# A change to a kernel

A Trainium2 kernel in raw Bass. Each change is traced through the code before it is run; then its result is given, and at the end why.

## The inputs

From the reference program:

~~~python
D_MODEL = 1024
BATCH = 1
SEQ = 128
DEPTH = 2
DEC_BATCH = 1
DEC_SEQ = 256
PAST_LEN = 128
GRID_W = 64
N_ATTN_LAYERS = (DEPTH + 1) // 2
N_FOURIER_LAYERS = DEPTH // 2
HEAD_DIM = 64
ATTN_WIDTH = D_MODEL // 2
N_HEADS = ATTN_WIDTH // HEAD_DIM
N_KV_HEADS = N_HEADS // 4
KV_GROUPS = N_HEADS // N_KV_HEADS
KV_WIDTH = N_KV_HEADS * HEAD_DIM
WINDOW = 128
Q_BLOCK = 128
POOL_WINDOWS = (2, 4, 8, 16)
POOL_GROUPS = len(POOL_WINDOWS)
POOL_WIDTH = D_MODEL // 2
POOL_GROUP_DIM = POOL_WIDTH // POOL_GROUPS
MIX_IN_A = ATTN_WIDTH + 2 * KV_WIDTH + POOL_WIDTH
MIX_OUT_A = ATTN_WIDTH + POOL_WIDTH
FOURIER_GROUPS = 4
FOURIER_WIDTH = D_MODEL
FOURIER_GROUP_DIM = FOURIER_WIDTH // FOURIER_GROUPS
N_EXPERT_GROUPS = 4
EXPERTS_PER_GROUP = 4
N_EXPERTS = N_EXPERT_GROUPS * EXPERTS_PER_GROUP
TOP_K = 2
D_EXPERT = D_MODEL // 2
ROPE_THETA = 10000.0
EPS = 1e-6
NEG = -1e30
kernel_name = "hybrid_dit_window_pool_fourier_hmoe_step"
~~~

The reference program's inputs, by name, type and shape:

~~~text
x_prompt: float32 [1, 128, 1024]
x_sample: float32 [1, 256, 1024]
cache_k: float32 [1, 1, 128, 2, 64]
cache_v: float32 [1, 1, 128, 2, 64]
c: float32 [1, 1024]
c_ctx: float32 [1024]
ada_w: float32 [2, 1024, 6144]
ada_b: float32 [2, 6144]
norm_mix: float32 [2, 1024]
norm_ffn: float32 [2, 1024]
a_w_in: float32 [1, 1024, 1280]
a_q_norm: float32 [1, 64]
a_k_norm: float32 [1, 64]
a_sink: float32 [1, 8]
pool_w: float32 [1, 4, 128, 128]
pool_scale: float32 [1, 512]
a_w_out: float32 [1, 1024, 1024]
f_w_in: float32 [1, 1024, 1024]
f_w_out: float32 [1, 1024, 1024]
router_g_w: float32 [2, 1024, 4]
router_g_b: float32 [2, 4]
router_e_w: float32 [2, 1024, 16]
router_e_b: float32 [2, 16]
moe_w1: float32 [2, 16, 1024, 512]
moe_w3: float32 [2, 16, 1024, 512]
moe_w2: float32 [2, 16, 512, 1024]
~~~

## The kernel

This version passes the check below. Parts that the changes do not touch are left out, as marked.

~~~python
from contextlib import ExitStack
import concourse.bass as bass
from concourse import mybir
import numpy as np
F32 = mybir.dt.float32
F32R = mybir.dt.float32r
BF16 = mybir.dt.bfloat16
I32 = mybir.dt.int32
ALU = mybir.AluOpType
ACT = mybir.ActivationFunctionType
AX = mybir.AxisListType
P = 128
D = 1024
KT = D // P
L = 2
SEQ = 128
DEC = 256
TOK = SEQ + DEC
NT = TOK // P
# ... lines 20 to 30 left out
NE = 16
NG = 4
EPG = 4
DE = 512
FC = DE // P
FG = 4
FD = D // FG
HALF = 512
BLK = 64
PAIRS = 2 * TOK
NPAIR = NE // 2
QUAD = 4 * BLK
NQUAD = NE // 4
NOV = (PAIRS - NE) // BLK
# ... lines 45 to 49 left out
NS = 6
SLOT = KT * HALF
ADA_C = 6 * D // HALF
W_IN_COLS = [256, 512, 512]
ADA = [(0, n) for n in range(10)] + [(1, n) for n in (0, 1, 2, 3, 6, 7, 8, 9)] + [(0, 10), (0, 11)] + \
      [(1, n) for n in (4, 5, 10, 11)]
GATE_CHUNKS = (4, 5, 10, 11)
MIX_GATE = [ADA.index((l, 4)) for l in range(L)]
LAST_GATE = [ADA.index((l, 10)) for l in range(L)]
# ... lines 59 to 144 left out
        self.banks, self.at, self.filled = banks, 0, 0
        self.emptied = {"act": 0, "dve": 0}
        self.last = {}
        self.of = {}
    def fill(self, key, who, bank=None):
# ... lines 150 to 153 left out
        before = None
        if bank in self.last:
# ... lines 156 to 158 left out
        self.of[key] = [bank, self.filled, who, None, before]
        self.last[bank] = key
# ... lines 161 to 163 left out
        self.of[key][3] = self.emptied[who]
    def add(self, key, who, bank=None):
        self.fill(key, who, bank)
        self.empty(key)
    def all_free(self):
        self.at = 0
        self.last = {}
def plan():
# ... lines 172 to 187 left out
    def norm(s, *tiles, step=t.add):
        for t_ in tiles:
            for q in range(2):
                step(("norm", s, t_, q), "dve" if q else "act")
    def project(l):
        for hh in range(2):
            for i in range(NT):
                t.add(("out", l, hh, i), "dve")
                if (hh, i) == (1, 1):
# ... lines 197 to 209 stand in the diff
        tokens(l, 2)
        ada_product(n + 1)
        ada_read(n)
        t.add(("rank", l), "dve")
        ada_read(n + 1)
    t.add("rows", "dve")
# ... lines 216 to 219 left out
    norm(0, 0, 1, step=t.fill)
# ... lines 221 to 297 left out
def build(nc, x_prompt, x_sample, cache_k, cache_v, ada_w,
# ... lines 299 to 301 left out
    turn, marks = plan()
# ... lines 303 to 324 left out
    R_MIX, R_FFN, R_CCTX, R_C, R_PS = 0, L * KT, 2 * L * KT, 2 * L * KT + KT, 2 * L * KT + 2 * KT
# ... lines 326 to 328 left out
    with ctx:
        slab_at = (nc.sbuf_base + 31) // 32 * 32
        slab = (nc.sbuf_usable_end - slab_at) // 32 * 32 - 64
        ctx.enter_context(nc.sbuf_tensor("slab", [P, slab // 4], F32))
        start, end = {}, [slab_at]
        def sb(name, shape, dt=F32):
            start[name] = end[0]
            n = int(np.prod(shape[1:])) * (2 if dt == BF16 else 4)
            end[0] += (n + 31) // 32 * 32
            assert end[0] <= slab_at + slab, (name, end[0] - slab_at - slab)
            return nc.alloc_sbuf_tensor_at(name, shape, dt, offset=start[name])
        def sb_over(name, shape, dt, of, skip=0):
            return nc.alloc_sbuf_tensor_at(name, shape, dt, offset=start[of] + 4 * skip)
        def sem(name):
            return ctx.enter_context(nc.semaphore(name))
        ring = sb("ring", [P, NS, SLOT])
# ... lines 345 to 348 left out
        gate_b = sb("gate_b", [P, 2, D])
        special = sb("special", [P, max(N_ATT, N_FOUR)])
        cst = sb("cst", [P, N_CONST])
        before_bf, ones_bf = (sb(f"{k}_bf", [P, P], BF16)[:, :] for k in ("before", "ones"))
# ... lines 353 to 412 left out
        aT = zone(2 * FC * BLK).rearrange("p (u k s) -> p u k s", u=2, k=FC)
        CT = zone(NT * QUAD).rearrange("p (t s) -> p t s", t=NT)
        weighted_rows = zone(TOK)
        lrow = weighted_rows
        S12 = special[:, 0:2 * NT * QUAD].rearrange("p (a t s) -> p a t s", a=2, t=NT)
        assert at <= 7424
        gated_rows = xT[:, 1].rearrange("p k s -> p (k s)")[:, 0:D]
        h_low = sb_over("h_low", [P, NT, D], F32R, "h")
        assert 2 * NT * QUAD + 2 * D <= N_ATT
        h_high = [sb_over(f"h_high{t}", [P, D], F32R, "special", 2 * NT * QUAD + t * D) for t in range(2)]
        h_high.append(sb("h_high2", [P, D], F32R))
        assert start["ckT_in"] == start["pool_ws"] + 4 * NPG * P and start["cv"] == start["ckT_in"] + 4 * KVW
        Sel = sb_over("Sel", [P, NT, QUAD], F32R, "pool_ws")
        acc = T[:, :, :].rearrange("p k n -> p (k n)").rearrange("p (t n) -> p t n", t=NT)
        scratch = special[:, 0:D]
# ... lines 428 to 446 left out
        G12 = rtile(2, NT)
        c12 = rtile(2, NT)
# ... lines 449 to 454 left out
        plan_i = sb("plan_i", [P, NOV + 1], I32)
        ys = sb("ys", [P, 2, D], F32R)
        Cs = sb("Cs", [P, 2, TOK], F32R)
        row_weight = sb("row_weight", [P, 2])
        def con(name, n=None):
            a, w = CONST[name]
            return cst[:, a:a + w]
# ... lines 462 to 467 left out
        ident = con("ident")
        banks = [ctx.enter_context(nc.psum_tensor(f"bank{i}", [P, HALF], F32)) for i in range(8)]
        psU, psT = banks[0:2]
        psC = psU
# ... lines 472 to 478 stand in the diff
        x_in = [sem(f"x_in{t}") for t in range(NT)]
        special_in = sem("special_in")
        full = sem("full")
        act_emptied = sem("act_emptied")
        dve_emptied = sem("dve_emptied")
        emptied = {"act": act_emptied, "dve": dve_emptied}
# ... lines 485 to 491 stand in the diff
        qk_squares = sem("qk_squares")
        qk_sums = sem("qk_sums")
        qk_rms_ready = sem("qk_rms_ready")
        qk_ready = sem("qk_ready")
        kv_out_ready = sem("kv_out_ready")
        p_max = sem("p_max")
# ... lines 498 to 500 left out
        x_ready = sem("x_ready")
# ... lines 502 to 504 left out
        plan_ready = sem("plan_ready")
        middle_out_done = sem("middle_out_done")
        sums_ready = sem("sums_ready")
        late_half = sem("late_half")
# ... lines 509 to 526 left out
        pairs = [{k: sem(f"{k}_{l}") for k in steps} for l in range(L)]
        overs = [{k: sem(f"over_{k}_{l}") for k in steps + ("weights", "done")} for l in range(L)]
        block = ctx.enter_context(nc.Block())
        def last_use(n):
            for l in range(L):
                q = n - n_exp[l]
                if 0 <= q < 3 * NE:
# ... lines 534 to 540 stand in the diff
            for first, keys in ((N_WIN, [("z", c, NT - 1) for c in range(len(W_IN_COLS))]),
                                (N_WOUT, [("out", 0, c, NT - 1) for c in range(2)]),
                                (N_FIN, [("uT", 4 * c + 3) for c in range(2)]),
                                (N_FOUT, [("out", 1, c, NT - 1) for c in range(2)])):
                if first <= n < first + len(keys):
                    return full, turn[keys[n - first]][1]
        def read_turn(n):
            return turn[("gate", n, 1) if ADA[n][1] in GATE_CHUNKS else ("adaT", n)]
        def stage_bank(key, e):
            bank, n, who, k, before = turn[key]
            taken[who] += 1
            assert k == taken[who], "an engine empties its banks in the plan's order"
            e.wait_ge(full, n)
            return banks[bank]
# ... lines 555 to 560 left out
        def _(sp):
            def weights(n, src):
                if n >= NS:
                    sp.wait_ge(*last_use(n - NS))
                sp.dma_start(ring[:, n % NS, 0:src.shape[1]], src).then_inc(arrived[n % NS], 16)
# ... lines 566 to 589 left out
            for l in range(L):
# ... lines 591 to 594 left out
                def expert(e, k, w):
                    n = n0 + k
                    sp.dma_start(ring[:, n % NS, :], w[l, bass.ds(e, 1), :, :].rearrange("a p n -> p (a n)"))\
                      .then_inc(arrived[n % NS], 16)
                items = [(0, moe_w1), (0, moe_w3), (1, moe_w1), (1, moe_w3), (0, moe_w2), (1, moe_w2)]
# ... lines 600 to 626 stand in the diff
                sp.dma_start(dst, x[:, i, :]).then_inc(out_done, 16)
            sp.wait_ge(out_done, 16 * NT)
            sp.wait_ge(kv_out_done, 32)
        @block.gpsimd
        def _(gp):
            gp.memset(router_w[:, :, :, :], 0.0)
            gp.memset(cond[:, :, :], 0.0).then_inc(zeroed, 1)
            gp.wait_ge(kv_out_ready, 1)
# ... lines 635 to 643 stand in the diff
        @block.scalar
        def _(act):
            act.dma_start(x[:, 0, :], x_prompt[0]).then_inc(x_in[0], 16)
            def emptied_inc(ins):
                ins.then_inc(act_emptied, 1)
# ... lines 649 to 677 left out
            def affine(s, t):
# ... lines 679 to 682 left out
                for k in range(4):
                    last = act.activation(T[:, k, t * P:(t + 1) * P], b[:, k * P:(k + 1) * P], ACT.Identity,
                                          scale=mcol[:, l, 3 * f + 1, k, c:c + 1], bias=mcol[:, l, 3 * f, k, c:c + 1])
                emptied_inc(last)
            def norm_ffn_act(l):
# ... lines 688 to 690 left out
                affine(s, 0)
# ... lines 692 to 698 stand in the diff
                mx, nmx, den, es = stats(i, half)
# ... lines 700 to 771 left out
            ada_product(16)
# ... lines 773 to 783 stand in the diff
                    act.activation(up_s[:, u, :], psU[:, :], ACT.Copy).then_inc(s["up_out"], 1)
                def silu(s, e):
                    act.wait_ge(s["mid_full"], e + 1)
                    mid = psT[:, :].rearrange("p (k s) -> p k s", k=FC)
                    act.activation(sil, mid[:, :, 0:BLK], ACT.Silu).then_inc(s["silu_out"], 1)
# ... lines 789 to 792 left out
                def down_high(s, p, b, w):
                    act.wait_ge(s["down_full"], p + 1)
                    act.wait_ge(s["comb_out"], p + 1)
                    for hh in range(2):
                        last = act.activation(ys[0:w, 0, HALF * hh:HALF * (hh + 1)], psD[hh][0:w, :], ACT.Copy,
                                              scale=row_weight[0:w, b:b + 1])
                    last.then_inc(s["down_high"], 1)
                def pair(p, b):
                    for u in range(2):
# ... lines 802 to 815 stand in the diff
                    with act.Fori(0, NOV) as j:
                        with act.If(j < blocks):
                            up_copy(overs[l], j, 0)
# ... lines 819 to 824 stand in the diff
                    ada_product(20)
# ... lines 826 to 851 left out
                    stage_bank("fM", act)
# ... lines 853 to 863 stand in the diff
                act.wait_ge(g_shifted, 2 * l + 2)
                act.activation(eg, dg, ACT.Exp)
                act.activation(ee, de, ACT.Exp).then_inc(g_exp, 1)
                ada_read(n + 1)
                moe(l)
                if l == 0:
                    act.wait_ge(sums_ready, 1)
                    act.dma_start(special[:, 0:N_FOUR], four_const).then_inc(special_in, 16)
        @block.vector
        def _(dve):
            def settle():
                dve.drain()
            def emptied_inc(ins):
                ins.then_inc(dve_emptied, 1)
            def bc(ap, *shape):
                return ap.to_broadcast([P, *shape])
            def norm(s, t):
                dve.wait_ge(rms_ready, NT * s + t + 1)
                dve.reciprocal(stat[:, 0, t:t + 1], stat[:, 1, t:t + 1])
                settle()
                dve.tensor_scalar(h[:, t, :], x[:, t, :], stat[:, 0, t:t + 1], None, ALU.mult).then_inc(normed, 1)
# ... lines 885 to 893 left out
            def ada_read(n):
# ... lines 895 to 901 left out
                if cc in (3, 9):
# ... lines 903 to 911 left out
                    dve.scalar_tensor_tensor(sc, sc, 1.0, gain, ALU.add, ALU.mult).then_inc(affine_ready, 1)
                    settle()
# ... lines 914 to 919 stand in the diff
                    for i in range(NT):
                        b = stage_bank(("out", l, hh, i), dve)
                        cs = slice(HALF * hh, HALF * (hh + 1))
                        n = NT * hh + i
                        gated = scratch[:, HALF * (n % 2):HALF * (n % 2 + 1)]
# ... lines 925 to 927 left out
                        if hh == 1:
                            last.then_inc(x_ready, 1)
# ... lines 930 to 936 stand in the diff
                dve.tensor_reduce(sg, sc4, AX.X, ALU.max)
                settle()
                dve.tensor_tensor(one, sc4, bc(sg.unsqueeze(2), NT, 4), ALU.is_equal)
# ... lines 940 to 959 stand in the diff
                settle()
                add_reduce(G12, MG)
                settle()
            def route(l):
# ... lines 964 to 997 left out
                for n, o in enumerate((o1, o2)):
                    dve.tensor_tensor(M12[:, n].rearrange("p t (g e) -> p t g e", g=NG),
# ... lines 1000 to 1005 stand in the diff
                dve.tensor_scalar(ge, rank, float(BLK), float(BLK * NE), ALU.is_ge, ALU.mult)
                dve.tensor_tensor(G, rank, bc(con("first").unsqueeze(1), NT, NE), ALU.add)
# ... lines 1008 to 1052 left out
            def moe(l):
# ... lines 1054 to 1061 left out
                    dve.tensor_tensor(aT[:, u], sil, mid[:, :, BLK:2 * BLK], ALU.mult).then_inc(s["act_cols"], 1)
                def down_low(s, p, b, w):
                    dve.wait_ge(s["down_high"], p + 1)
                    for hh in range(2):
                        cs = slice(HALF * hh, HALF * (hh + 1))
                        last = dve.scalar_tensor_tensor(ys[0:w, 1, cs], psD[hh][0:w, :], row_weight[0:w, b:b + 1],
                                                        ys[0:w, 0, cs], ALU.mult, ALU.subtract)
                    last.then_inc(s["down_out"], 1)
                def add_back(s, p, n0=0, n1=2 * NT, out=psB):
                    for n in range(n0, n1):
# ... lines 1072 to 1109 stand in the diff
                            settle()
                            weighted(o, BLK)
                            dve.wait_ge(o["gathered"], j + 1)
                            dve.tensor_copy(xT[:, 0, :, 0:BLK], psX[0][:, :].rearrange("p (k s) -> p k s", k=KT))\
                               .then_inc(o["x_cols"], 1)
                            hidden(o, j, 0)
# ... lines 1116 to 1141 stand in the diff
            dve.memset(Ms[:, NT, :], 0.0)
            b = stage_bank("rows", dve)
            dve.wait_ge(zeroed, 1)
            dve.tensor_copy(colv[:, :], b[:, 0:N_ROWS])
            dve.tensor_copy(bcol[:, :], b[:, P:P + N_BROWS])
# ... lines 1147 to 1290 left out
        def _(pe):
            def begin(key):
                bank, n, who, k, before = turn[key]
                if before is not None:
                    pe.wait_ge(emptied[before[0]], before[1])
                return banks[bank]
# ... lines 1297 to 1336 left out
            def norm(s, *tiles):
                for t in tiles:
                    pe.wait_ge(normed, NT * s + t + 1)
                    for q in range(2):
                        b = begin(("norm", s, t, q))
                        for k in range(4):
                            j = 4 * q + k
                            last = pe.transpose(b[:, k * P:(k + 1) * P], h[:, t, j * P:(j + 1) * P], ident)
                        last.then_inc(full, 1)
            def normed_cols(s, t=NT - 1):
                done_by(("norm", s, t, 0), ("norm", s, t, 1))
            def project(l, n0):
                for hh in range(2):
                    w = item(n0 + hh)
                    for i in range(NT):
# ... lines 1352 to 1361 left out
                        last.then_inc(full, 1)
                        if (hh, i) == (1, 1):
# ... lines 1364 to 1371 stand in the diff
                        last = pe.transpose(b[:, q * P:(q + 1) * P], T[:, 4 * hh + q, t * P:(t + 1) * P], ident)
                    last.then_inc(full, 1)
            def route(l):
# ... lines 1375 to 1382 stand in the diff
                        cs = slice(t * P, (t + 1) * P)
                        last = pe.matmul(logits[32 * q:32 * q + 32, cs], router_w[:, l, k, :], T[:, k, cs],
                                         start=(k < 4), stop=(k >= 4), skip_group_check=True)
                last.then_inc(full, 1)
                tokens(l, 1)
                done_by(("logits", l))
                b = begin(("router", l))
                for t in range(NT):
                    last = pe.transpose(b[:, t * P:(t + 1) * P], lrow[:, t * P:(t + 1) * P], ident)
                last.then_inc(full, 1)
                tokens(l, 2)
                n = LAST_GATE[l]
                ada_product(n + 1)
                ada_read(n)
                b = begin(("rank", l))
                pe.wait_ge(ms_ready, l + 1)
                pe.matmul(b[:, 0:(NT + 1) * NE], before_bf, Ms.rearrange("p t e -> p (t e)"),
                          start=True, stop=False, skip_group_check=True)
# ... lines 1401 to 1407 left out
            def moe(l):
# ... lines 1409 to 1437 left out
                def combine_rows(s, s0, w):
                    for t in range(NT):
                        last = pe.transpose(psC[0:w, t * P:(t + 1) * P], CT[:, t, s0:s0 + w], ident)
# ... lines 1441 to 1453 stand in the diff
                    q, half, b = p // 2, p % 2, p % 2
                    first, last, late = p == 0, p == NPAIR - 1, p >= NPAIR - 2
                    taken = (p - 2) * (2 * NT)
                    def weights(k, kk):
                        n = n0 + 6 * p + k
                        pe.wait_ge(arrived[n % NS], 16 * (n // NS + 1))
                        return ring[:, n % NS, :].rearrange("p (k n) -> p k n", k=kk)
                    def backs(n0, n1):
# ... lines 1462 to 1467 stand in the diff
                                if n == 2:
                                    pe.wait_ge(s["x_cols"], 4 * (q + 1) + 2 * half + 2)
                                if n == 4:
# ... lines 1471 to 1477 stand in the diff
                                pe.wait_ge(s["x_cols"], 4 * (q + 1))
                            if p > 0:
                                pe.wait_ge(s["comb_out"], p)
                            if p >= 2:
                                pe.wait_ge(s["back_out"], taken + 5)
                        else:
                            pe.wait_ge(s["up_out"], p * 2 + 1)
                        up(s, q % 2, 2 * BLK * half + BLK * u, weights(2 * u, KT), weights(2 * u + 1, KT))
# ... lines 1486 to 1492 stand in the diff
                            gather_step(4 * (q + 1) + 2 * half + u)
                        pe.wait_ge(s["up_out"], p * 2 + u + 1)
                        if u == 1 or p > 0:
                            pe.wait_ge(s["act_cols"], p * 2 + u)
# ... lines 1497 to 1499 left out
                    if half == 0:
                        pe.wait_ge(s["weighted"], q + 1)
                    combine_rows(s, 2 * BLK * half, 2 * BLK)
                    if p > 0:
                        pe.wait_ge(s["down_out"], p)
# ... lines 1505 to 1538 stand in the diff
                            middle(o, 0)
                            combine_rows(o, 0, BLK)
                            pe.wait_ge(o["act_cols"], j + 1)
                            for n in range(2 * FC):
                                done = down(n // 2, n % 2, ow[2:])
                            done.then_inc(o["down_full"], 1)
                            pe.wait_ge(o["comb_out"], j + 1)
# ... lines 1546 to 1559 stand in the diff
            pe.transpose(b[:, 0:N_ROWS], rows[:, :], ident[0:N_ROWS, 0:N_ROWS])
            pe.transpose(b[:, P:P + N_BROWS], brows[:, :], ident[0:N_BROWS, 0:N_BROWS])
            pe.transpose(b[:, 2 * P:2 * P + N_ROWS], rows_silu[:, :], ident[0:N_ROWS, 0:N_ROWS]).then_inc(full, 1)
# ... lines 1563 to 1729 left out
def kernel(**inputs):
# ... lines 1731 to 1733 left out
    arrays, args = {}, []
    for name in NAMES:
        arrays[name] = np.ascontiguousarray(inputs[name])
# ... lines 1737 to 1740 left out
    def by_partition(w, widths):
        k = w.shape[-2] // P
        out, at = [], 0
        for n in widths:
            b = w[..., at:at + n].reshape(*w.shape[:-2], k, P, n)
            out.append(np.ascontiguousarray(np.swapaxes(b, -3, -2)).reshape(*w.shape[:-2], P, k * n))
            at += n
        return out
    arrays["ada_w"] = np.stack(by_partition(arrays["ada_w"], [HALF] * ADA_C), 1)
# ... lines 1750 to 1757 stand in the diff
                          ("four_const", fourier_columns())):
        arrays[name] = np.concatenate([np.asarray(v, np.float32) for v in columns.values()], 1)
    for name, a in arrays.items():
        args.append(nc.dram_tensor(f"in_{name}", a.shape, F32, kind="ExternalInput").ap())
    outs = {"y_prompt": (1, SEQ, D), "y_sample": (1, DEC, D),
            "new_cache_k": (1, 1, SEQ, NKV, HD), "new_cache_v": (1, 1, SEQ, NKV, HD)}
    for name, shape in outs.items():
        args.append(nc.dram_tensor(name, shape, F32, kind="ExternalOutput").ap())
# ... lines 1766 to 1768 left out
~~~

## The check

Each version is built for the chip and then run in the instruction-level simulator with its race detector on. The run must end, and the outputs must be finite and agree with the reference within bounds. A version can fail by a data race, a semaphore race, a deadlock, NaN or inf, wrong values, a read of memory that it has not written, or a refusal by the build. The simulator fills memory that was never written with NaN and refuses most reads of bytes that still belong to an earlier tile.

## Change 1, to the kernel above

~~~diff
--- before.py
+++ after.py
@@ -197,13 +197,13 @@
                     norm(2 * l + 1, 0)
         norm(2 * l + 1, 1)
         ada_product(LAST_GATE[l])
+        tokens(l, 0)
         norm(2 * l + 1, 2)
     def tokens(l, i):
         for h in range(2):
-            t.add(("tokens", l, i, h), "act")
+            t.add(("tokens", l, i, h), "dve")
     def route(l):
         n = LAST_GATE[l]
-        tokens(l, 0)
         t.add(("logits", l), "act")
         tokens(l, 1)
         t.add(("router", l), "dve")
@@ -472,7 +472,7 @@
         psX, psD, psK = banks[2:4], banks[4:6], banks[6:8]
         psB = [*psK, *psX, psU, psT]
         psB_last = [*psK, *psX, *psK]
-        psB_end = [*psK, *psD, *psK]
+        psB_end = [*psK, psD[0], *psK, psD[1]]
         arrived = [sem(f"arrived{i}") for i in range(NS)]
         small_in = sem("small_in")
         params_in = sem("params_in")
@@ -485,7 +485,7 @@
         cond_rows = sem("cond_rows")
         cols_ready = sem("cols_ready")
         zeroed = sem("zeroed")
-        h_low_out = sem("h_low_out")
+        h_high_out = sem("h_high_out")
         normed = sem("normed")
         affine_ready = sem("affine_ready")
         rms_ready = sem("rms_ready")
@@ -534,7 +534,7 @@
                     p, m = q // 6, q % 6
                     if m < 4:
                         return pairs[l]["up_full"], 2 * p + m // 2 + 1
-                    return pairs[l]["down_full"], p + 1
+                    return pairs[l]["down_full"], p + 1 + (p == NPAIR - 1)
             for m in range(len(ADA)):
                 if ada_at(m) == n:
                     return full, turn[("ada", m)][1]
@@ -600,27 +600,31 @@
                 for k, (u, w) in enumerate(items):
                     sp.wait_ge(*last_use(n0 + k - NS))
                     expert(u, k, w)
-                for p in range(1, NPAIR):
-                    for k, (u, w) in enumerate(items[:5] if p == NPAIR - 1 else items):
+                for p in range(1, NPAIR - 1):
+                    for k, (u, w) in enumerate(items):
                         sp.wait_ge(*last_use(n0 + 6 * p + k - NS))
                         expert(2 * p + u, 6 * p + k, w)
-                last = n0 + 6 * NPAIR - 1
-                sp.wait_ge(*last_use(last - NS))
-                src, dst = moe_w2[l, NE - 1], ring[:, last % NS, :]
-                sp.dma_start(dst[:, 0:SLOT // 2], src[:, 0:SLOT // 2]).then_inc(arrived[last % NS], 16)
-                sp.dma_start(dst[:, SLOT // 2:], src[:, SLOT // 2:]).then_inc(late_half, 16)
                 sp.wait_ge(plan_ready, l + 1)
                 blocks = sp.value_load(plan_i[0:1, NOV:NOV + 1], min_val=0, max_val=NOV)
                 with sp.If(blocks > 0):
                     with sp.Fori(0, NOV) as j:
                         with sp.If(j < blocks):
-                            sp.wait_ge(s["down_full"], NPAIR)
+                            sp.wait_ge(s["down_full"], NPAIR - 1)
                             sp.wait_ge(o["done"], j + 1)
                             ex = sp.value_load(plan_i[0:1, bass.ds(j, 1)], min_val=0, max_val=NE - 1)
                             for m, w in enumerate((moe_w1, moe_w3, moe_w2)):
                                 sp.dma_start(ring[:, m, :], w[l, bass.ds(ex, 1), :, :].rearrange("a p n -> p (a n)"))\
                                   .then_inc(o["weights"], 16)
                 sp.wait_ge(o["done"], blocks + 1)
+                p = NPAIR - 1
+                for k, (u, w) in enumerate(items[:5]):
+                    sp.wait_ge(*last_use(n0 + 6 * p + k - NS))
+                    expert(2 * p + u, 6 * p + k, w)
+                last = n0 + 6 * NPAIR - 1
+                sp.wait_ge(*last_use(last - NS))
+                src, dst = moe_w2[l, NE - 1], ring[:, last % NS, :]
+                sp.dma_start(dst[:, 0:SLOT // 2], src[:, 0:SLOT // 2]).then_inc(arrived[last % NS], 16)
+                sp.dma_start(dst[:, SLOT // 2:], src[:, SLOT // 2:]).then_inc(late_half, 16)
             for i in range(NT):
                 sp.wait_ge(x_ready, 3 * NT + i + 1)
                 dst = y_prompt[0] if i == 0 else y_sample[0, (i - 1) * P:i * P, :]
@@ -635,9 +639,6 @@
             gp.dma_start(new_k[0, 0].rearrange("s h d -> s (h d)"), qk[:, 0, AW:QKW]).then_inc(kv_out_done, 16)
             gp.dma_start(new_v[0, 0].rearrange("s h d -> s (h d)"), z[:, 0, AW + KVW:AW + 2 * KVW]).then_inc(kv_out_done, 16)
             for l in range(L):
-                for t in range(NT):
-                    gp.wait_ge(act_emptied, turn[("tokens", l, t, 1)][3])
-                    gp.tensor_tensor(h_low[:, t, :], h[:, t, :], h_high[t][:, :], ALU.subtract).then_inc(h_low_out, 1)
                 last = turn[("tokens", l, NT - 1, 1)]
                 gp.wait_ge(full, last[1])
                 gp.memset(acc[:, :, :], 0.0).then_inc(zeroed, 1)
@@ -692,7 +693,14 @@
                 rms(s, 2)
                 affine(s, 1)
                 ada_product(LAST_GATE[l])
+                high_part(l, 0)
                 affine(s, 2)
+            def high_part(l, i):
+                for hh in range(2):
+                    key = ("tokens", l, i, hh)
+                    act.wait_ge(full, turn[key][1])
+                    act.activation(h_high[i][:, HALF * hh:HALF * (hh + 1)], banks[turn[key][0]][:, :], ACT.Copy)\
+                       .then_inc(h_high_out, 1)
             def exps(i, half):
                 act.wait_ge(p_max, 2 * i + half + 1)
                 w = SEQ if i == 0 else TOK
@@ -773,11 +781,6 @@
             turned(2, 0)
             ada_product(17)
             turned(2, 1)
-            def tokens(l, i):
-                for hh in range(2):
-                    b = stage_bank(("tokens", l, i, hh), act)
-                    act.activation(h_high[i][:, HALF * hh:HALF * (hh + 1)], b[:, :], ACT.Copy)
-                    emptied_inc(act.activation(h[:, i, HALF * hh:HALF * (hh + 1)], b[:, :], ACT.Copy))
             def moe(l):
                 def up_copy(s, e, u):
                     act.wait_ge(s["up_full"], e + 1)
@@ -802,14 +805,14 @@
                         up_copy(pairs[l], p * 2 + u, u)
                         silu(pairs[l], p * 2 + u)
                     comb_copy(pairs[l], p, b, 2 * BLK)
-                    down_high(pairs[l], p, b, 2 * BLK)
+                    if p < NPAIR - 1:
+                        down_high(pairs[l], p, b, 2 * BLK)
                 for step in range(4):
                     act.wait_ge(pairs[l]["gathered"], step + 1)
                     act.activation(xT[:, 0, 2 * step:2 * step + 2, :], psX[step % 2][:, :].rearrange("p (k s) -> p k s", k=2),
                                    ACT.Copy).then_inc(pairs[l]["x_cols"], 1)
-                with act.Fori(0, NPAIR // 2) as i:
-                    for b in range(2):
-                        pair(i * 2 + b, b)
+                for p in range(NPAIR - 1):
+                    pair(p, p % 2)
                 act.wait_ge(plan_ready, l + 1)
                 blocks = act.value_load(plan_i[0:1, NOV:NOV + 1], min_val=0, max_val=NOV)
                 with act.If(blocks > 0):
@@ -819,6 +822,11 @@
                             silu(overs[l], j)
                             comb_copy(overs[l], j, 0, BLK)
                             down_high(overs[l], j, 0, BLK)
+                pair(NPAIR - 1, 1)
+                for hh in range(2):
+                    act.wait_ge(pairs[l]["down_full"], NPAIR + hh)
+                    act.activation(ys[:, 0, HALF * hh:HALF * (hh + 1)], psD[hh][:, :], ACT.Copy,
+                                   scale=row_weight[:, 1:2]).then_inc(pairs[l]["down_high"], 1)
             for l in range(L):
                 if l == 1:
                     rms(2, 0)
@@ -853,11 +861,10 @@
                     middle_out(FG - 1)
                     emptied_inc(act.drain())
                 norm_ffn_act(l)
-                tokens(l, 0)
                 b = stage_bank(("logits", l), act)
                 emptied_inc(act.activation(lrow, b[:, 0:TOK], ACT.Copy))
-                tokens(l, 1)
-                tokens(l, 2)
+                high_part(l, 1)
+                high_part(l, 2)
                 n = LAST_GATE[l]
                 ada_product(n + 1)
                 ada_read(n)
@@ -914,6 +921,12 @@
             def ada(n0, n1):
                 for n in range(n0, n1):
                     ada_read(n)
+            def low_part(l, i):
+                for hh in range(2):
+                    cs = slice(HALF * hh, HALF * (hh + 1))
+                    dve.wait_ge(h_high_out, 2 * NT * l + 2 * i + hh + 1)
+                    b = stage_bank(("tokens", l, i, hh), dve)
+                    emptied_inc(dve.tensor_tensor(h_low[:, i, cs], b[:, :], h_high[i][:, cs], ALU.subtract))
             def gated_add(l):
                 dve.wait_ge(act_emptied, turn[("gate", MIX_GATE[l] + 1, 1)][3])
                 for hh in range(2):
@@ -930,7 +943,9 @@
                             if i > 0:
                                 affine(2 * l + 1, i - 1)
                             norm(2 * l + 1, i)
+                low_part(l, 0)
                 affine(2 * l + 1, NT - 1)
+                low_part(l, 1)
             def add_reduce(out, in_):
                 return dve.tensor_reduce(out, in_, AX.X, ALU.add)
             def first_largest(one):
@@ -940,20 +955,25 @@
                 settle()
             descending = con("desc").unsqueeze(1)
             g6 = G12.rearrange("p a t -> p (a t)")
-            c6 = c12.rearrange("p a t -> p (a t)")
-            S6 = S12.rearrange("p a t s -> p (a t) s")
             def one_hot(s, w):
-                dve.tensor_tensor(S6[:, :, 0:w], bc(con("iota")[:, 0:w].unsqueeze(1), 2 * NT, w),
-                                  bc(g6.unsqueeze(2), 2 * NT, w), ALU.is_equal)
-                settle()
-                dve.tensor_tensor(Sel[:, :, 0:w], S12[:, 0, :, 0:w], S12[:, 1, :, 0:w], ALU.add)\
-                   .then_inc(s["sel_ready"], 1)
+                for t in range(NT):
+                    dve.tensor_scalar(S12[:, 0, t, 0:w], con("iota")[:, 0:w], G12[:, 0, t:t + 1], None, ALU.is_equal)
+                settle()
+                for t in range(NT):
+                    last = dve.scalar_tensor_tensor(Sel[:, t, 0:w], con("iota")[:, 0:w], G12[:, 1, t:t + 1],
+                                                    S12[:, 0, t, 0:w], ALU.is_equal, ALU.add)
+                last.then_inc(s["sel_ready"], 1)
             def weighted(s, w):
+                for t in range(NT):
+                    dve.tensor_scalar(S12[:, 1, t, 0:w], con("iota")[:, 0:w], G12[:, 1, t:t + 1], c12[:, 1, t:t + 1],
+                                      ALU.is_equal, ALU.mult)
+                settle()
+                for t in range(NT):
+                    last = dve.scalar_tensor_tensor(CT[:, t, 0:w], S12[:, 0, t, 0:w], c12[:, 0, t:t + 1],
+                                                    S12[:, 1, t, 0:w], ALU.mult, ALU.add)
+                last.then_inc(s["weighted"], 1)
+                settle()
                 dve.tensor_scalar(g6, g6, -float(w), None, ALU.add)
-                dve.tensor_tensor(S6[:, :, 0:w], S6[:, :, 0:w], bc(c6.unsqueeze(2), 2 * NT, w), ALU.mult)
-                settle()
-                dve.tensor_tensor(CT[:, :, 0:w], S12[:, 0, :, 0:w], S12[:, 1, :, 0:w], ALU.add)\
-                   .then_inc(s["weighted"], 1)
                 settle()
             def slots_of_tokens():
                 dve.tensor_tensor(MG, M12, bc(G.unsqueeze(1), 2, NT, NE), ALU.mult)
@@ -1000,6 +1020,7 @@
                                       bc(og.unsqueeze(3), NT, NG, EPG), bc(o.unsqueeze(2), NT, NG, EPG), ALU.mult)
                 settle()
                 dve.tensor_tensor(Ms[:, 0:NT, :], M12[:, 0], M12[:, 1], ALU.add).then_inc(ms_ready, 1)
+                low_part(l, 2)
                 b = stage_bank(("rank", l), dve)
                 rank = b[:, 0:NT * NE].rearrange("p (t e) -> p t e", t=NT)
                 count = b[:, NT * NE:(NT + 1) * NE]
@@ -1072,38 +1093,68 @@
                         dve.wait_ge(s["back_full"], p * (2 * NT) + (n + 1))
                         a = acc[:, n // 2, HALF * (n % 2):HALF * (n % 2 + 1)]
                         dve.tensor_tensor(a, a, out[n][:, :], ALU.add).then_inc(s["back_out"], 1)
+                def gated_sums():
+                    settle()
+                    dve.wait_ge(act_emptied, turn[("gate", LAST_GATE[l] + 1, 1)][3])
+                    for i in range(NT):
+                        dve.tensor_tensor(acc[:, i, :], acc[:, i, :], gate_b[:, min(i, 1), :], ALU.mult)
+                    settle()
+                    for i in range(NT):
+                        dve.tensor_tensor(x[:, i, :], x[:, i, :], acc[:, i, :], ALU.add)
+                    settle()
+                def last_low(hh):
+                    cs = slice(HALF * hh, HALF * (hh + 1))
+                    dve.wait_ge(s["down_high"], NPAIR + hh)
+                    dve.scalar_tensor_tensor(ys[:, 1, cs], psD[hh][:, :], row_weight[:, 1:2], ys[:, 0, cs],
+                                             ALU.mult, ALU.subtract).then_inc(s["down_out"], 1)
+                def last_back(j):
+                    i, hh = j % NT, j // NT
+                    cs = slice(HALF * hh, HALF * (hh + 1))
+                    dve.wait_ge(s["back_full"], (NPAIR - 1) * 2 * NT + j + 1)
+                    gated = gated_rows[:, HALF * (j % 2):HALF * (j % 2 + 1)]
+                    dve.tensor_tensor(gated, psB_end[j][:, :], gate_b[:, min(i, 1), cs], ALU.mult)\
+                       .then_inc(s["back_out"], 1)
+                    settle()
+                    ins = dve.tensor_tensor(x[:, i, cs], x[:, i, cs], gated, ALU.add)
+                    if hh:
+                        ins.then_inc(x_ready, 1)
+                        if l == 0 and i > 0:
+                            norm(2, i - 1)
                 def pair(s, p, b):
                     q, half = p // 2, p % 2
-                    if p > 0:
+                    if 0 < p < NPAIR - 1:
                         down_low(s, p - 1, 1 - b, 2 * BLK)
                     if half == 0 and q + 1 < NQUAD:
                         one_hot(s, QUAD)
                         settle()
-                    late = p >= NPAIR - 2
+                    late = p == NPAIR - 2
                     for u in range(2):
-                        if late:
+                        if p == NPAIR - 1:
+                            if u == 0:
+                                add_back(s, p - 1, 0, 2 * NT, psB_last)
+                        elif late:
                             add_back(s, p - 1, NT * u, NT * (u + 1), psB_last)
                         else:
                             gather_out(s, 4 * (q + 1) + 2 * half + u)
                         hidden(s, p * 2 + u, u)
+                        if p == NPAIR - 1 and u == 0:
+                            gated_sums()
                     if half == 1 and q + 1 < NQUAD:
                         dve.wait_ge(s["comb_full"], p + 1)
                         weighted(s, QUAD)
-                    if p > 0 and not late:
+                    if 0 < p < NPAIR - 2:
                         add_back(s, p - 1)
                 s, o = pairs[l], overs[l]
+                dve.sem_inc(o["done"], 1)
                 dve.wait_ge(zeroed, l + 2)
                 dve.wait_ge(s["gathered"], 4)
-                for p in range(NPAIR):
+                for p in range(NPAIR - 1):
                     pair(s, p, p % 2)
-                last = NPAIR - 1
-                down_low(s, last, 1, 2 * BLK)
+                down_low(s, NPAIR - 2, 0, 2 * BLK)
                 dve.wait_ge(plan_ready, l + 1)
-                dve.sem_inc(o["done"], 1)
                 blocks = dve.value_load(plan_i[0:1, NOV:NOV + 1], min_val=0, max_val=NOV)
                 with dve.If(blocks > 0):
                     add_back(o, 0, out=3 * psK)
-                    dve.memset(Cs[:, 1, :].bitcast(F32), 0.0)
                     with dve.Fori(0, NOV) as j:
                         with dve.If(j < blocks):
                             one_hot(o, BLK)
@@ -1116,26 +1167,15 @@
                             down_low(o, j, 0, BLK)
                             add_back(o, j + 1, out=3 * psK)
                             dve.drain().then_inc(o["done"], 1)
+                    dve.memset(Cs[:, 0, :].bitcast(F32), 0.0)
                 dve.drain().then_inc(sums_ready, 1)
-                dve.wait_ge(act_emptied, turn[("gate", LAST_GATE[l] + 1, 1)][3])
-                for i in range(NT):
-                    dve.tensor_tensor(acc[:, i, :], acc[:, i, :], gate_b[:, min(i, 1), :], ALU.mult)
-                settle()
-                for i in range(NT):
-                    dve.tensor_tensor(x[:, i, :], x[:, i, :], acc[:, i, :], ALU.add)
-                settle()
-                for n in range(2 * NT):
-                    i, cs = n // 2, slice(HALF * (n % 2), HALF * (n % 2 + 1))
-                    dve.wait_ge(s["back_full"], last * 2 * NT + n + 1)
-                    gated = gated_rows[:, HALF * (n % 2):HALF * (n % 2 + 1)]
-                    dve.tensor_tensor(gated, psB_end[n][:, :], gate_b[:, min(i, 1), cs], ALU.mult)\
-                       .then_inc(s["back_out"], 1)
-                    settle()
-                    ins = dve.tensor_tensor(x[:, i, cs], x[:, i, cs], gated, ALU.add)
-                    if n % 2:
-                        ins.then_inc(x_ready, 1)
-                        if l == 0 and i > 0:
-                            norm(2, i - 1)
+                pair(s, NPAIR - 1, 1)
+                last_low(0)
+                last_back(0)
+                last_back(1)
+                last_low(1)
+                for j in range(2, 2 * NT):
+                    last_back(j)
             dve.wait_ge(small_in, loads[small_in])
             dve.tensor_copy(before_bf, con("before"))
             dve.tensor_copy(ones_bf, con("ones"))
@@ -1364,8 +1404,10 @@
                             norm(2 * l + 1, 0)
                 norm(2 * l + 1, 1)
                 ada_product(LAST_GATE[l])
+                tokens(l, 0)
                 norm(2 * l + 1, 2)
             def tokens(l, t):
+                normed_cols(2 * l + 1, t)
                 for hh in range(2):
                     b = begin(("tokens", l, t, hh))
                     for q in range(4):
@@ -1375,8 +1417,6 @@
                 pe.wait_ge(params_in, loads[params_in])
                 logits = begin(("logits", l))
                 for t in range(NT):
-                    if t == NT - 1:
-                        tokens(l, 0)
                     normed_cols(2 * l + 1, t)
                     for k in range(KT):
                         q = k % 4
@@ -1441,13 +1481,13 @@
                     last.then_inc(s["comb_full"], 1)
                 def down(k, hh, ws):
                     for u, w2 in enumerate(ws):
-                        last = pe.matmul(psD[hh][BLK * u:BLK * (u + 1), :], aT[:, u, k, :], w2[:, k, HALF * hh:HALF * (hh + 1)],
+                        last = pe.matmul(psD[hh][BLK * u:BLK * (u + 1), :], aT[:, u, k, :], w2[:, FC * hh + k, :],
                                          start=(k == 0), stop=(k == FC - 1), skip_group_check=True)
                     return last
-                def back(s, n, b, w, out):
+                def back(s, n, b, w, bank):
                     t, hh = n // 2, n % 2
                     for part in range(2):
-                        last = pe.matmul(out[n][:, :], Cs[0:w, b, t * P:(t + 1) * P],
+                        last = pe.matmul(bank[:, :], Cs[0:w, b, t * P:(t + 1) * P],
                                          ys[0:w, part, HALF * hh:HALF * (hh + 1)], start=(part == 0), stop=(part == 1))
                     last.then_inc(s["back_full"], 1)
                 def pair(p):
@@ -1462,6 +1502,8 @@
                         for n in range(n0, n1):
                             if n == 0:
                                 pe.wait_ge(s["down_out"], p)
+                            if n == 0 and last:
+                                pe.wait_ge(sums_ready, l + 1)
                             if late and n >= 4:
                                 pe.wait_ge(s["back_out"], taken + 2 * NT + n - 3)
                             if not late:
@@ -1471,7 +1513,7 @@
                                     pe.wait_ge(s["comb_out"], p + 1)
                                 if n == 5:
                                     pe.wait_ge(s["act_cols"], p * 2 + 2)
-                            back(s, n, 1 - b, 2 * BLK, psB_last if late else psB)
+                            back(s, n, 1 - b, 2 * BLK, (psB_last if late else psB)[n])
                     for u in range(2):
                         if u == 0:
                             if half == 0:
@@ -1486,7 +1528,10 @@
                         if late:
                             if u == 0 and p >= 2:
                                 pe.wait_ge(s["back_out"], taken + 2 * NT)
-                            backs(NT * u, NT * (u + 1))
+                            if not last:
+                                backs(NT * u, NT * (u + 1))
+                            elif u == 0:
+                                backs(0, 2 * NT)
                         else:
                             if u == 0 and p >= 2:
                                 pe.wait_ge(s["back_out"], taken + 4)
@@ -1505,34 +1550,53 @@
                         if not late:
                             backs(0, 2 * NT)
                     pe.wait_ge(s["act_cols"], p * 2 + 2)
-                    ws = (weights(4, FC), weights(5, FC))
-                    for n in range(2 * FC):
-                        if last and n == FC:
-                            pe.wait_ge(late_half, 16 * (l + 1))
-                        done = down(n // 2, n % 2, ws)
+                    ws = (weights(4, 2 * FC), weights(5, 2 * FC))
+                    if not last:
+                        for n in range(2 * FC):
+                            done = down(n // 2, n % 2, ws)
+                        done.then_inc(s["down_full"], 1)
+                        return
+                    def last_backs(hh):
+                        pe.wait_ge(s["down_out"], NPAIR + hh)
+                        for t in range(NT):
+                            j = NT * hh + t
+                            if j >= 3 and j < 5:
+                                pe.wait_ge(s["back_out"], (NPAIR - 1) * 2 * NT + j - 2)
+                            back(s, 2 * t + hh, 1, 2 * BLK, psB_end[j])
+                    pe.wait_ge(s["comb_out"], NPAIR)
+                    for k in range(FC):
+                        done = down(k, 0, ws)
                     done.then_inc(s["down_full"], 1)
-                pe.wait_ge(h_low_out, NT * (l + 1))
+                    pe.wait_ge(late_half, 16 * (l + 1))
+                    for k in range(FC):
+                        if k == 2:
+                            last_backs(0)
+                        done = down(k, 1, ws)
+                    done.then_inc(s["down_full"], 1)
+                    last_backs(1)
+                pe.wait_ge(dve_emptied, turn[("tokens", l, NT - 1, 1)][3])
                 for n in range(4):
                     gather_step(n)
-                for p in range(NPAIR):
+                for p in range(NPAIR - 1):
                     pair(p)
                 pe.wait_ge(plan_ready, l + 1)
                 blocks = pe.value_load(plan_i[0:1, NOV:NOV + 1], min_val=0, max_val=NOV)
                 with pe.If(blocks > 0):
-                    pe.wait_ge(s["comb_out"], NPAIR)
-                    pe.wait_ge(s["down_out"], NPAIR)
-                    pe.wait_ge(s["back_out"], (NPAIR - 1) * 2 * NT)
+                    pe.wait_ge(s["comb_out"], NPAIR - 1)
+                    pe.wait_ge(s["down_out"], NPAIR - 1)
+                    pe.wait_ge(s["back_out"], (NPAIR - 2) * 2 * NT)
+                    pe.wait_ge(s["act_cols"], 2 * NPAIR - 2)
                     for n in range(2 * NT):
                         if n >= 2:
                             pe.wait_ge(o["back_out"], n - 1)
-                        back(o, n, 1, 2 * BLK, 3 * psK)
+                        back(o, n, 0, 2 * BLK, psK[n % 2])
                     with pe.Fori(0, NOV) as j:
                         with pe.If(j < blocks):
                             pe.wait_ge(o["sel_ready"], j + 1)
                             gather(o, psX[0], 0, KT, BLK)
                             pe.wait_ge(o["x_cols"], j + 1)
                             pe.wait_ge(o["weights"], j * 48 + 48)
-                            ow = [ring[:, m, :].rearrange("p (k n) -> p k n", k=KT if m < 2 else FC) for m in range(3)]
+                            ow = [ring[:, m, :].rearrange("p (k n) -> p k n", k=KT) for m in range(3)]
                             up(o, 0, 0, ow[0], ow[1])
                             pe.wait_ge(o["weighted"], j + 1)
                             pe.wait_ge(o["up_out"], j + 1)
@@ -1546,14 +1610,8 @@
                             pe.wait_ge(o["down_out"], j + 1)
                             for n in range(2 * NT):
                                 pe.wait_ge(o["back_out"], j * (2 * NT) + (2 * NT + n - 1))
-                                back(o, n, 0, BLK, 3 * psK)
-                pe.wait_ge(sums_ready, l + 1)
-                pe.wait_ge(s["comb_out"], NPAIR)
-                pe.wait_ge(s["down_out"], NPAIR)
-                for n in range(2 * NT):
-                    if n >= 4:
-                        pe.wait_ge(s["back_out"], (NPAIR - 1) * 2 * NT + n - 3)
-                    back(s, n, 1, 2 * BLK, psB_end)
+                                back(o, n, 0, BLK, psK[n % 2])
+                pair(NPAIR - 1)
             pe.wait_ge(small_in, loads[small_in])
             pe.wait_ge(cond_rows, 1)
             b = begin("rows")
@@ -1750,8 +1808,8 @@
     arrays["a_w_in"] = np.concatenate(by_partition(arrays["a_w_in"][0], W_IN_COLS), 1)
     for name in ("a_w_out", "f_w_in", "f_w_out"):
         arrays[name] = np.stack(by_partition(arrays[name][0], [HALF, HALF]))
-    for name, n in (("moe_w1", DE), ("moe_w3", DE), ("moe_w2", D)):
-        arrays[name] = by_partition(arrays[name], [n])[0]
+    for name, widths in (("moe_w1", [DE]), ("moe_w3", [DE]), ("moe_w2", [HALF, HALF])):
+        arrays[name] = np.concatenate(by_partition(arrays[name], widths), -1)
     arrays["rows"] = np.concatenate([arrays.pop(name).reshape(-1, P) for name in
                                      ("norm_mix", "norm_ffn", "c_ctx", "c", "pool_scale", "ada_b")])
     for name, columns in (("const", constant_columns()), ("att_const", attention_columns()),
~~~

### Trace

1. Hunks in order.
- Plan: `tokens(l, 0)` moves between `ada_product(LAST_GATE[l])` and `norm(.., 2)`; the owner of the tokens turns goes from act to dve.
- `psB_end` becomes [K0,K1,D0,K0,K1,D1].
- `h_low_out` is replaced by `h_high_out`.
- `last_use` of w2 items gains +1 for the last pair.
- sp: last-pair weights load after the overflow loop; the wait inside the loop is `down_full >= NPAIR-1`.
- gpsimd: the h_low subtraction goes.
- act: `high_part` is added, `tokens` removed, the pair loop unrolled to 7, the last pair placed after overflow.
- dve: `low_part`, per-t `one_hot` and `weighted`, `gated_sums`, `last_low`, `last_back`.
- pe: `tokens` waits on normed columns; `down` indexes `FC*hh+k`; `pair(NPAIR-1)` follows overflow.
- Host: moe_w2 laid out as two halves.

2. Plan order against PE. Project: norm 1, ada_product, tokens 0, norm 2. PE project has the same. Route: plan gives logits, tokens 1, router, tokens 2; PE gives `begin(("logits", l))`, tokens 1, router, tokens 2. These agree.

3. Plan order against each emptying engine. DVE-owned turns in plan order: out(...) and among and after them norm q=1 of tiles 0 and 1, tokens 0, norm q=1 of tile 2, tokens 1, router, tokens 2, rank. DVE code: `affine(…, i-1)`, then `low_part(l, 0)`, `affine(NT-1)`, `low_part(l, 1)`, route (router), `low_part(l, 2)` after `ms_ready`, then rank. `ada_read(n)` lies before rank in the plan for the gate; the adaT turns are keyed elsewhere, and LAST_GATE is a gate chunk whose turns act seems to own, since `gated_sums` waits on `act_emptied` for it. Orders match.
The act side: norm q=0 of tile 2, logits, then gates. `high_part` takes no turn, only `act.wait_ge(full, turn[key][1])`. Matches.

4. Can a tokens bank be reused before act has read it? DVE empties it after `dve.wait_ge(h_high_out, 2*NT*l + 2*i + hh + 1)`, and `high_part` increments per half. Counts: six per layer, i=0 gives 1,2; i=2 gives 5,6; l=1 starts at 7. Correct. Act and DVE reading one bank at once is excluded by the same wait: DVE reads hh only after act finished hh. Act's hh+1 is another bank, if the plan gives consecutive fills different banks; a refill of the same bank would wait on dve_emptied.

5. Is there a deadlock around tokens 0? PE tokens 0 comes after ada_product(LAST_GATE) and needs `normed_cols(.., 0)`, the emptying of norm tile 0 by act and dve. Act: affine 0, rms 2, affine 1, ada_product, high_part 0, affine 2. DVE: affine(.., 1) at i=2, norm(.., 2), then low_part 0. PE norm 2 waits `normed` for tile 2, issued by DVE before low_part 0. PE reaches tokens 0 without needing low_part unless a bank wraps; its wrap waits concern earlier turns. No cycle.

6. The T columns. `tokens` transposes T of tile t after affine t on both engines. For t=1: in route, after the logits loop with `normed_cols` for all. Fine. h_low overlays `h`: `h_low = sb_over("h_low", ..., "h")`. `low_part(l, 0)` writes h_low[:, 0], the bytes of h[:, 0]. Its last readers are PE norm transposes of tile 0, completed before the full of tokens 0 in PE order. h[:, 1] in low_part 1 is written after PE norm 1 as well, and low_part 2 after norm 2. Orders hold.

7. h_high aliases special. `h_high[0], h_high[1]` lie at special offset 2*NT*QUAD = 1536, to 3584 floats. `scratch = special[:, 0:D]` is 0..1024, used by gated_add. No overlap with h_high[0]. But what does special hold at the moment high_part(l, 0) runs? It now runs during project, and its contents for the mixing are attention or Fourier data. For l=0, attention reads of special must be over; PE's project starts after mixing, and act's high_part waits on a full turn that PE issues after the out projections. The out products consume all mixed data, so constants in special used on PE are complete. DVE reads before out also precede. For l=1 Fourier constants: the Fourier products precede the out projection in PE order. Closed. Formerly tokens 0 ran little later.

8. Sel overlays pool_ws, S12 is special 0..1536. `one_hot` writes S12[:,0], then Sel from iota==G2 plus S12[:,0]. `weighted` writes S12[:,1], then CT = S12[:,0]*c1 + S12[:,1]. G12 is decremented after. Between one_hot and weighted G12 must not be decremented: the decrement is only in weighted. Order per pair: one_hot at half 0, weighted at half 1 of the same q. Initial quad comes in left-out route code. Does scratch, used later, overlap S12[:,0]? It is used only in gated_add. The scalar G12[:,0,t:t+1] is fp32 if rtile is F32. Both instructions have SBUF inputs [128, ...] starting at partition 0. Sel rewritten at pair q while PE gathers: DVE earlier awaited gathered, at `dve.wait_ge(s["gathered"], 4)` or in gather_out. Same site as earlier.

9. CT for the overflow: `weighted(o, BLK)` rewrites CT and `one_hot(o, BLK)` rewrites S12. The deferred last pair 7 needs its CT columns 128..255 of quad 3: `combine_rows(s, 2*BLK*half, 2*BLK)` with half=1 in `pair(7)`. That now executes after the overflow loop. If blocks > 0, `weighted(o, BLK)` overwrote CT[:, t, 0:64] only; columns 128..255 survive. `CT[:, t, 0:w]` with w=64: safe. S12 0:w is no longer needed by quad 3.

10. xT for the last pair. In overflow, `xT[:, 0, :, 0:BLK]` is written. `pair(7)` uses `up(s, q % 2, 2*BLK*half + BLK*u, ...)` with q=3: xT[:,1], columns 128 to 255. xT[:,1] survives overflow. But `gated_rows = xT[:, 1].rearrange(...)[:, 0:D]` covers the first 1024 floats of xT[:,1], i.e. k=0..3 at 256 wide. last_back writes gated_rows after down of pair 7, whose up is complete. last_back(0) runs after back_full, PE in order. Closed.

11. ys and Cs. Pair 6 results: b=0. Act `comb_copy(p=6, b=0)` writes Cs[:,0]; overflow writes Cs[:,0] with b=0 and `back(o, n, 0, BLK…)`. In the blocks branch, pair 6's back runs first as `back(o, n, 0, 2*BLK, psK[...])` from Cs[:,0], 6 times on o. Then in pair 7 `backs(0, 2*NT)` repeats pair 6's back with 1-b=0, and Cs[:,0] was zeroed by `dve.memset(Cs[:, 0, :]...)`. Product is zero as ys is finite, so pair 6 is added once. With blocks=0, pair 6 comes in normally. The memset races with PE overflow backs? add_back(o, j+1) waited back_full. And PE waits `sums_ready` at n==0. Act comb_copy for p=7 writes Cs[:,1]. Good. Cs[:,1] from pair 5: backs done.

12. row_weight b=0 in overflow; pair 7 uses 1. row_weight[:,1:2] rewritten by comb_copy(7). Fine.

13. `down_out` counts: down_low for p=0..5 in pairs 1..6, then p=6 explicitly, giving 7; last_low gives 8, 9 per layer-specific semaphore. PE `wait_ge(down_out, NPAIR + hh)`: 8, 9. `down_high`: 7 then 8, 9; DVE waits NPAIR+hh. `down_full`: 7, then 8, 9; act waits 8, 9. sp last_use for p=7, m≥4: 9. p=6: 7. Correct.

14. back_out: PE at late p=6: taken=24; u=0 wait 30 = adds of pairs 0..4 (5*6). DVE: adds p-1 at pairs 1..5 give 5*6=30. Then pair 6 adds pair 5: 36. Pair 7: taken=30, wait 36, then n>=4 waits 30+6+n-3 = 37, 38: psB_last = [K0,K1,X0,X1,K0,K1], n=4 reuses K0 after add 1. Right. DVE at pair 7 u=0: add_back(6) gives 42 before hidden. last_backs: base 42; j=3 waits 43 (K0 free), j=4 waits 44. j=0,1 in K0,K1: used by pair 6 n=4,5, needing back_out 41, 42. `last_backs(0)` waits down_out>=8, after DVE's add_back. Closed.

15. psD bank. j=2 writes D0 after last_low(0) read it (down_out 8). Act read D0 before that. j=5 writes D1 after down_out 9. last_backs(0) occurs at k==2 in the hh=1 group; banks differ, so D1's accumulation group is undisturbed. But j=2's D0 write against act reading D1: different bank. DVE order: last_low(0), last_back(0), last_back(1), last_low(1), then j=2. PE: hh=0 backs j=0,1,2 issue without DVE past last_low(0); then down 2,3; down_full 9; act copies; last_low(1). j=3 waits 43 by last_back(0). No cycle.
`last_back` j: i=j%3, hh=j//3 matches `back(s, 2*t+hh …)` in bank psB_end[j].
psD D0 pair 7 start: PE waits down_out>=7 through backs. Overflow down_low on psD: done waited by sums_ready.

16. comb bank psC=psU: `last_backs` needs Cs[:,1]; PE waits `comb_out` NPAIR. In `backs`, n==0 waits down_out 7 and sums_ready. When is psU, psX used? In pair 7, `if u == 0: ... else wait up_out`. u=0,half=1: the else of left-out lines waits x_cols 16, comb_out 7, back_out taken+... psX in overflow: gather(o, psX[0]) after PE waits back_out 36: pair 5's adds. x_cols by DVE. psT in overflow: `act_cols >= 14` added. psU: comb_out 7. At up of pair 7, psU from overflow: o comb_out waited.
But up of pair 7 is issued before the sums_ready wait; act's o copies of psU are waited by comb_out j+1. psT middle comes after backs. Good.

17. Ring for overflow: slots 0..2. sp waits down_full 7, so pair 6 items finished. But pair 7's weights load after overflow, with slots (n0+42+k)%6; last_use for n-6 belongs to pair 6. `o["done"]` = blocks+1: 1 from the opening sem_inc, then j+1. The sp wait for overflow writes `o["done"] >= j+1` with done first at 1: satisfied early, but down_full 7 orders. Final wait blocks+1. Does sp see PE finished reading? done follows add_back. Prefetch: weights of pair 7 load when done>=1 and slots free, so still early if blocks is zero. Are there already ring loads into slots 0..2 beyond pair 6? No: pair 7's come after. However `last_use(n)` for next-layer items refers to pair 7; act semantics unchanged. `arrived` order is unchanged.
`dve.sem_inc(o["done"], 1)` at start against the later `dve.drain().then_inc`: same engine, ordered.

18. The next-layer items, n after pair 7: sp loads via `last_use`. Late half item: arrived gets 16 for the first half, late_half the second. The host layout places columns 0..511 for all k in the first half [FC*HALF=2048 = SLOT/2]. `w2[:, FC*hh+k, :]`, with k=KT slices of 512: right. PE waits late_half before hh=1. Other expert w2 `weights(4, 2*FC)`: 8 slices of 512. ow[2] uses KT=8. Correct.

19. gated_sums on DVE runs in pair 7 after hidden(u=0), with acc complete: pair 6's add precedes. Pair 7 skips acc. The gate turn wait: act's `ada_read(n + 1)` precedes moe. acc is T: next use at norm. `sums_ready` now fires before gated_sums. Act at l=0: after moe, `act.wait_ge(sums_ready, 1)` then DMA into `special[:, 0:N_FOUR]`. This overwrites S12 and the start of h_high[0]. Readers after sums_ready: pair 7 DVE has q=3, half=1: q+1<NQUAD false, no weighted. PE gathers with h_high: all gathers done before pair 6 ended or in overflow. CT is zoned elsewhere. Act itself issues the DMA after pair 7. Closed. acc is cleared by gpsimd in l=1 after full turns, which follow.
The norm(2, i-1) in last_back writes h: h_low overlays h, gathers done. norm(2, NT-1) is in left-out or later code; before, the same point.

20. gpsimd `acc` memset: waits full for tokens 2; T read by logits and tokens, all earlier PE. DVE/act writes of T earlier. Fine. The gathers wait `dve_emptied` for tokens 2; that implies h_high_out 6. Value count 3 is dve's.

21. rank-phase: low_part(l, 2) waits act's high_part 2, which follows logits and high_part 1; DVE router precedes. PE tokens 2 needs the router; no DVE dependence on rank. Act's ada_product waits follow PE. No cycle.
h_high dtype F32R written by act, read by DVE in fp32 subtraction from PSUM: one PSUM input. Rounding to F32R is then the same as in the gpsimd form.

22. Every suspicion closes. The riskiest new access is the deferred pair 7 sharing psK, psD, Cs[:,0] with overflow; it is closed by `pe.wait_ge(sums_ready, l + 1)` and the Cs memset. The remaining risk is bank assignment in unseen plan lines and act's unlisted pair waits. The forecast is a pass.

Verdict before the run: it passes the check (chance of passing: 73 in 100).

### Result

The version passed the check. It also gave the right result on a Trainium2 chip.

## Why change 1 passed

A near version failed with a data race:

~~~text
RaceCondition: Single-core race (core 0)
READ(T_52) without proper synchronization with prior op WRITE(T_52) which is DVE instruction #376, but this READ is only synchronized with DVE instructions through #375.
Prior Instruction I-2048 : DVE TensorTensor wait:S[back_full_0]>=39 out=[dt.float32@T_52_set+1024:[[3072, 128], [1, 512]]] in=[dt.float32@T_52_set+1024:[[3072, 128], [1, 512]], dt.float32@bank2_set:[[512, 128], [1, 512]]] op=AluOpType.add  update:S[back_out_0]++1
[cut]
~~~

From that version to this one (the hunks that bear on the fault; 18 others are left out):

~~~diff
--- before.py
+++ after.py
@@ -1098,4 +1095,5 @@
                         dve.tensor_tensor(a, a, out[n][:, :], ALU.add).then_inc(s["back_out"], 1)
                 def gated_sums():
+                    settle()
                     dve.wait_ge(act_emptied, turn[("gate", LAST_GATE[l] + 1, 1)][3])
                     for i in range(NT):
~~~

The weakest place is the accumulator handover in the last pair. `add_back(s, p - 1, 0, 2 * NT, psB_last)` writes `acc`, then `hidden`, then `gated_sums` reads it. All are DVE work, and the Trainium skill's VectorE page says queue order does not make a same-engine read-after-write safe. The opening `settle()` of `gated_sums`, a drain, orders them.

The near version lacks only that line there. Its prior op waits `back_full_0>=39` and reads `bank2`. Pair 6's adds wait 37 to 42, so 39 is n=2, from `psX[0]` into `acc[:, 1, 0:512]`, matching `T_52_set+1024`. The reader is cut off; likely it is the `acc` by `gate_b` multiply. PE's waits on `back_out` 37 and 38 for n=4 and 5 cover the n=0 and n=1 adds indirectly, which fits "only synchronized with DVE instructions through #375"; n=2 is the first uncovered.

In the kernel before the change, `dve.drain().then_inc(sums_ready, 1)` stood before these multiplies, with only the wait on `act_emptied` between. The change puts pair 6's six adds after that drain, so the multiplies need a drain of their own.

The deciding rule comes from the message and the skill page. The near version on a chip: not run.

The trace in hindsight. The forecast was right, but step 19 decided the critical place on order alone: "acc complete: pair 6's add precedes". The add does precede; what makes the read safe is `settle()` in `gated_sums`, which no step names.

Step 16 is false in "waits x_cols 16": that wait stands under `if half == 0`, and pair 7 has half 1. At u=0 it waits `comb_out` 7 and `back_out` 30 + 5 = 35.

Step 10 is false in "after down of pair 7": `last_backs(0)` is issued at `k == 2` of the second half's down products, so `last_back(0)` can run before down is complete. Its conclusion stands, because `up` of pair 7, the reader of `xT[:, 1]`, is complete by then.

The pass settles for the simulator the doubts left in step 22: bank assignment in unseen plan lines and act's waits in left-out helpers. Steps 3, 4, 8 and 16 rested partly on such lines.

To carry over. When work on one VectorE queue is moved so that a new write falls after the drain that formerly preceded its reader, look for a drain or semaphore wait between that write and the read; queue order does not close it.
